# A change to a kernel

A Trainium2 kernel in Tile. Each change is traced through the code before it is run; then its result is given, and at the end why.

## The inputs

From the reference program:

~~~python
D_MODEL = 2048
BATCH = 1
SEQ = 256
DEPTH = 1
MLA_HEADS = 8
MLA_Q_RANK = 512
MLA_KV_RANK = 256
MLA_NOPE_DIM = 128
MLA_ROPE_DIM = 64
MLA_QK_DIM = MLA_NOPE_DIM + MLA_ROPE_DIM
MLA_V_DIM = 128
MLA_WIDTH = MLA_HEADS * MLA_V_DIM
ROPE_THETA = 10000.0
Q_BLOCK = 128
NEG_INF = -1e30
GLA_HEADS = 4
GLA_VALUE_DIM = D_MODEL // 2
GLA_KEY_DIM = GLA_VALUE_DIM // 2
GLA_HEAD_K = GLA_KEY_DIM // GLA_HEADS
GLA_HEAD_V = GLA_VALUE_DIM // GLA_HEADS
GLA_GATE_RANK = 16
GLA_GATE_TAU = 16.0
GLA_CHUNK = 64
MIX_WIDTH = MLA_WIDTH + GLA_VALUE_DIM
IN_SPLITS = (MLA_Q_RANK, MLA_KV_RANK, MLA_ROPE_DIM,
             GLA_KEY_DIM, GLA_KEY_DIM, GLA_VALUE_DIM, GLA_GATE_RANK, GLA_VALUE_DIM)
IN_COLS = sum(IN_SPLITS)
D_FF = -(-8 * D_MODEL // (3 * 256)) * 256
N_MOD = 6
RMS_EPS = 1e-6
N_META = 16
HEAD_DIM = 128
FOX_HEADS = 6
FOX_W = FOX_HEADS * HEAD_DIM
DIFF_HEADS = 4
DIFF_QK = 64
DIFF_V = 128
DIFF_W = DIFF_HEADS * DIFF_V
CONV_CH = 768
CONV_WIDTH = 31
D_FF_2 = 5632
O_FQ = 0
def setup_inputs(seed=0):
    out = dict(first_inputs(seed))
    for name, value in second_inputs(seed + 1).items():
        if name != "x":
            out[name + "_2"] = value
    return out
def setup_inputs(seed=0):
    import zlib
    import numpy as np
    out = dict(_drawn_inputs(seed))
    spreads = {}
    factors = {'g_pre_mix': 2.675,
     'g_post_mix': 3.994,
     'g_q': 8.0,
     'g_kv': 5.933,
     'g_gla': 13.775,
     'g_pre_ffn': 4.081,
     'g_post_ffn': 16.978,
     'b_f_2': 48.255,
     'lam_q1_2': 200.0,
     'lam_k1_2': 4.9,
     'lam_q2_2': 33.472,
     'lam_k2_2': 20.035,
     'g_sub_2': 53.874,
     'b_dw_2': 22.354,
     'ln_b_2': 119.866,
     'ln_g_2': 44.708,
     'g_pre_mix_2': 3.128,
     'g_post_mix_2': 12.417,
     'g_pre_ffn_2': 3.314,
     'g_post_ffn_2': 14.428}
    for name, (base, spread) in spreads.items():
        noise = np.random.default_rng([zlib.crc32(name.encode()), seed]).standard_normal(out[name].shape)
        drawn = base * np.exp(spread * noise) if base else spread * noise
        out[name] = __import__('jax').numpy.asarray(drawn.astype(out[name].dtype))
    for name, factor in factors.items():
        out[name] = (out[name] * factor).astype(out[name].dtype)
    return out
~~~

## The kernel

This version passes the check below. Parts that the changes do not touch are left out, as marked.

~~~python
import math
from collections import deque
from contextlib import ExitStack, contextmanager
import numpy as np
import concourse.bacc as bacc
import concourse.bass as bass
import concourse.tile as tile
from concourse import mybir
from concourse.bass_utils import run_bass_kernel_spmd
F32 = mybir.dt.float32
F32R = mybir.dt.float32r
BF16 = mybir.dt.bfloat16
I32 = mybir.dt.int32
U32 = mybir.dt.uint32
AF = mybir.ActivationFunctionType
ALU = mybir.AluOpType
AX = mybir.AxisListType
PSUM = bass.MemoryType.PSUM
T = 256
D = 2048
KT = 16
NM = 16
L = T + NM
HQ = L - 14
FF = 44
PE_ADA = (2, 4, 3)
CHUNKS = ((0, 2), (2, 6), (6, 10), (10, 14), (14, 16))
PARTS = ((0, 15), (15, 15), (30, 14))
NEG = -1.0e30
TWO_PI_7 = (6.25, 0.03271484375, 0.000469207763671875, 1.2516975402832031e-06,
            3.958120942115784e-09, 1.0231815394945443e-11, 2.1538326678737072e-14)
TWO_PI_12 = (6.28125, 0.0019350051879882812, 3.019813448190689e-07)
MAGIC = 12582912.0
INV_FREQ = np.array([
    0x3f800000, 0x3f3ff911, 0x3f0ff59a, 0x3ed7e89b, 0x3ea1e89b, 0x3e72d423, 0x3e361887, 0x3e088d77,
    0x3dcccccd, 0x3d99940d, 0x3d6655c2, 0x3d2cba15, 0x3d0186e3, 0x3cc2434f, 0x3c91ad39, 0x3c5a7bf2,
    0x3c23d70a, 0x3bf5b9b0, 0x3bb8449c, 0x3b8a2e77, 0x3b4f3e38, 0x3b1b690d, 0x3ae91528, 0x3aaec98e,
    0x3a83126f, 0x3a44948c, 0x3a136a16, 0x39dd1725, 0x39a5cb60, 0x3978a815, 0x393a7753, 0x390bd472,
], np.uint32).view(np.float32)
COLS = {}
_n = 0
for _name, _w in (
    ("b_ada", 96), ("g_pre_mix", 16), ("g_post_mix", 16), ("g_pre_ffn", 16), ("g_post_ffn", 16),
    ("g_q", 4), ("g_kv", 2),
    ("g_pre_mix_2", 16), ("g_post_mix_2", 16), ("g_pre_ffn_2", 16), ("g_post_ffn_2", 16),
    ("g_sub_2", 1), ("w_dw_2", 186), ("b_dw_2", 6), ("ln_g_2", 6), ("ln_b_2", 6), ("w_ffn_conv_2", 132),
    ("inv_freq", 1), ("c", 16), ("rope_sign", 1),
):
    COLS[_name] = (_n, _w)
    _n += _w
NCOLS = _n
KC = {n: i * 128 for i, n in enumerate(("ident", "tri", "swap", "dup", "swapdup", "mask"))}
TILES2 = ([("ff", 0)] + [(k, i) for i in range(6) for k in ("ca", "cg")]
          + [(k, i) for i in range(4) for k in ("dq", "dk", "dv")]
          + [(k, i) for i in range(6) for k in ("fq", "fk", "fv")])
ORDER1 = list(range(8, 16)) + list(range(8))
ORDER2 = list(range(10, 16)) + list(range(6, 10)) + list(range(6))
def pipe(items, stages, every=1):
    n = len(items)
    for t in range((n - 1) * every + len(stages)):
        for s in reversed(range(len(stages))):
            i, rest = divmod(t - s, every)
            if rest == 0 and 0 <= i < n:
                stages[s](items[i])
        yield
class Sides:
    def __init__(self):
        self.q = deque()
    def add(self, gen):
        self.q.append(gen)
    def pump(self, n=1):
        while n and self.q:
            try:
                next(self.q[0])
                n -= 1
            except StopIteration:
                self.q.popleft()
    def drain(self):
        while self.q:
            self.pump(1)
class Kernel:
    RAW, PIECES = 4, 3
    def __init__(self, nc, tc, ctx, I, out, dbg=None):
        self.nc, self.tc, self.I, self.out, self.dbg = nc, tc, I, out, dbg
        pool = lambda name, bufs, **kw: ctx.enter_context(tc.tile_pool(name=name, bufs=bufs, **kw))
# ... lines 86 to 91 left out
        self.pp = pool("psum", 8, space=PSUM)
        self.raw_pools = {"raw": (pool("raw", self.RAW), self.RAW)}
        self.n = 0
        self.items, self.next_dma, self.next_item = [], 0, 0
        self.used, self.raws, self.cur = {}, {}, None
        self.ready = deque()
# ... lines 98 to 103 left out
    def nm(self, s):
        self.n += 1
        return f"{s}_{self.n}"
    @contextmanager
    def phase(self, h2=0, h1=0, f=False, raw=0, own=None):
        old = {k: getattr(self, k, None) for k in ("p2", "p1", "fp", "pc")}
        with ExitStack() as st:
            pool = lambda name, bufs: st.enter_context(self.tc.tile_pool(name=self.nm(name), bufs=bufs))
# ... lines 112 to 117 left out
            if h1:
                self.p1 = pool("heap1", h1)
            if raw:
                self.raw_pools[own or "rawx"] = (pool("rawx", raw), raw)
                self.issue_dma()
            yield
        for k, v in old.items():
            setattr(self, k, v)
        if raw:
            del self.raw_pools[own or "rawx"]
    def h2(self, shape, dt=F32, s="h2"):
        return self.p2.tile(shape, dt, tag="h2", name=self.nm(s))
    def hid(self):
        if self.yp:
            return self.ytile()
        return self.h2([128, 2, T], F32R, s="hid")
    def hh(self, shape, dt=F32R, s="hh"):
        return self.hp.tile(shape, dt, tag="hh", name=self.nm(s))
    def h1(self, shape, dt=F32, s="h1"):
        return self.p1.tile(shape, dt, tag="h1", name=self.nm(s))
    def sm(self, shape, dt=F32, s="sm"):
        return self.sp.tile(shape, dt, tag="sm", name=self.nm(s))
    def const(self, shape, dt=F32, s="c", pool=None):
        return (pool or self.cp).tile(shape, dt, name=self.nm(s), tag=self.nm(s))
    def own(self, shape, dt=F32, s="own"):
        return self.const(shape, dt, s, self.pc)
    def ps(self, s="ps"):
        return self.pp.tile([128, 512], F32, tag="ps", name=self.nm(s))
    def col(self, name, i=0, n=1):
        o, w = COLS[name]
        return self.cols[:, o + i:o + i + n]
    def add_w(self, ap, pieces, pool="raw"):
        self.items.append(("w", ap, pieces, pool))
    def ada_item(self, v, j, pool="raw"):
        if v in PE_ADA:
            return ("rows", self.I["w_ada_rows"][PE_ADA.index(v), j], (v, j), pool)
        return ("ada", self.I["w_ada"][v, j], (v, j), pool)
    def issue_dma(self):
        while self.next_dma < min(len(self.items), self.dma_limit):
            j = self.next_dma
            _, ap, _, key = self.items[j]
            if key not in self.raw_pools:
                return
            pool, bufs = self.raw_pools[key]
            if self.used.get(key, 0) >= bufs:
                return
            self.used[key] = self.used.get(key, 0) + 1
            self.next_dma += 1
            n = ap.shape[1]
            raw = pool.tile([128, 2048], F32, tag="raw", name=self.nm("raw"))
            self.nc.sync.dma_start(raw[:, :n], ap)
            self.raws[j] = raw
    def split_next(self):
        nc = self.nc
        while self.cur is None:
            if self.next_item == len(self.items):
                return False
            j = self.next_item
            self.next_item += 1
            kind, ap, info, key = self.items[j]
            raw = self.raws.pop(j)
            if kind == "ada":
                self.gemv(raw, *info)
                self.used[key] -= 1
                self.issue_dma()
            elif kind == "rows":
                self.ready.append((raw, info, key))
            else:
                self.cur = [raw, list(info), 0, key]
        raw, left, o, key = self.cur
        n = left.pop(0)
        hi = self.wp.tile([128, 1024], F32R, tag="whi", name=self.nm("whi"))
        lo = self.wp.tile([128, 1024], F32R, tag="wlo", name=self.nm("wlo"))
        nc.scalar.copy(hi[:, :n], raw[:, o:o + n])
        nc.vector.tensor_tensor(out=lo[:, :n], in0=raw[:, o:o + n], in1=hi[:, :n].bitcast(F32), op=ALU.subtract)
        self.cur[2] = o + n
        if not left:
            self.cur = None
            self.used[key] -= 1
            self.issue_dma()
        self.ready.append((hi, lo, n))
        self.n_ready += 1
        return True
    def fill(self):
        while self.n_ready < self.PIECES - 1 and self.split_next():
            pass
    def take(self):
        self.rows()
        p = self.ready.popleft()
        self.n_ready -= 1
        self.fill()
        self.take_no += 1
        if self.pending_ada and self.take_no >= self.ada_due:
            self.finish_ada()
        return p
    def rows(self):
        while self.ready and isinstance(self.ready[0][1], tuple):
            raw, (v, j), key = self.ready.popleft()
            if j == 0:
                self.pa = self.ps("pa")
            for g in range(4):
                self.nc.tensor.matmul(self.pa[32 * g:32 * g + 32, :], self.c32[:, j, :],
                                      raw[:, 512 * g:512 * g + 512], start=(j == 0), stop=(j == 15),
                                      skip_group_check=True)
            self.used[key] -= 1
            self.issue_dma()
            if j == 15:
                self.nc.scalar.copy(self.arows, self.pa)
                def fin(c=v * 16):
                    ps = self.ps("pa2")
                    for i in range(4):
                        self.nc.tensor.matmul(ps[:, i:16:4], self.arows[:, i * 128:i * 128 + 128],
                                              self.ident[:, 0:128:32], start=(i == 0), stop=True,
                                              skip_group_check=True)
                    self.nc.vector.tensor_tensor(out=self.ada[:, c:c + 16], in0=ps[:, 0:16],
                                                 in1=self.col("b_ada", c, 16), op=ALU.add)
                self.pending_ada = fin
                self.ada_due = self.take_no + 2
    def finish_ada(self):
        if self.pending_ada:
            self.pending_ada()
            self.pending_ada = None
    def gemv_first(self):
        while self.items[self.next_item][0] == "ada":
            _, _, info, key = self.items[self.next_item]
            self.gemv(self.raws.pop(self.next_item), *info)
            self.next_item += 1
            self.used[key] -= 1
            self.issue_dma()
    def flush(self):
        d, self.deferred = self.deferred, []
        for f in d:
            f()
    def gemv(self, raw, v, j):
        c = v * 16 + j
        self.nc.vector.scalar_tensor_tensor(out=raw, in0=raw, scalar=1.0, in1=self.csilu, op0=ALU.mult,
                                            op1=ALU.mult, accum_out=self.ada[:, c:c + 1])
        if self.startup:
            self.ada_bias(c, 1)
            if v == 0:
                self.group_ready(j)
        elif j == 15:
            self.ada_bias(v * 16, 16)
            if v == 5:
                self.nc.vector.tensor_tensor(out=self.mod2, in0=self.ada[:, 80:96],
                                             in1=self.col("g_post_ffn", 0, 16), op=ALU.mult)
    def ada_bias(self, c, n):
        a = self.ada[:, c:c + n]
        self.nc.vector.tensor_tensor(out=a, in0=a, in1=self.col("b_ada", c, n), op=ALU.add)
    def mm3(self, ps, whi, wlo, xhi, xlo, start, stop, share=False):
        mm = self.nc.tensor.matmul
        mm(ps, whi, xhi, start=start, stop=False, skip_group_check=share)
        mm(ps, whi, xlo, start=False, stop=False, skip_group_check=share)
        mm(ps, wlo, xhi, start=False, stop=stop, skip_group_check=share)
    def split_hi_lo(self, dst, src, W, eng=None):
        self.nc.scalar.copy(dst[:, 0, :W], src)
        self.nc.vector.tensor_tensor(out=dst[:, 1, :W], in0=src, in1=dst[:, 0, :W].bitcast(F32), op=ALU.subtract)
    def rstd_from(self, ps, W, n, eps, out=None):
        nc = self.nc
        r = self.h1([128, W], s="rstd") if out is None else out
        nc.scalar.activation(r, ps, AF.Sqrt, scale=1.0 / n, bias=self.eps[eps])
        nc.vector.reciprocal(r, r)
        return r
    def plan(self):
        I = self.I
        self.prog = []
        rest, base = [], 0
        for c, (k0, k1) in enumerate(CHUNKS):
            slots = 2 * (k1 - k0)
            done = 0
            def share(i):
                nonlocal done
                while done < len(rest) * (i + 1) // slots:
                    done += 1
                    self.put_g2(rest[done - 1])
            for k in range(k0, k1):
                self.items.append(self.ada_item(1, k, "start"))
                share(2 * (k - k0))
                self.items.append(self.ada_item(0, k, "start"))
                share(2 * (k - k0) + 1)
                self.add_w(I["w_g1"][k], (896,))
                self.prog.append(("g1", k))
            n = 3 * (k1 - k0) // 2
            rest = [(c, i, base + i) for i in range(n)]
            base += n
        self.n_main = len(self.prog)
        lo = len(self.items)
        for it in rest:
            self.put_g2(it)
        self.add_w(I["w_uk"], (1024, 1024))
        self.add_w(I["w_uv"], (1024, 1024))
        for j in range(4):
            self.add_w(I["w_uq"][j], (768, 768))
        for n in range(16):
            self.add_w(I["w_out"][n], (1024, 1024))
        self.mix_ada(lo, len(self.items) - 1, (2, 4, 3))
        n = len(self.items)
        self.ffn_items("")
        self.mix_ada(n + 2, n + 28, (5,))
        for i in range(21):
            for c in range(2):
                self.add_w(I["w_in2"][i, c], (1024, 1024))
        self.add_w(I["w_in2_last"], (1024, 1024))
        for n in range(KT):
            self.add_w(I["w_out2"][n], (1024, 1024))
        self.ffn_items("2")
    def put_g2(self, it):
        c, i, j = it
        self.add_w(self.I["w_g2"][j], (1024, 1024))
        self.prog += [("g2", c, 2 * i), ("g2", c, 2 * i + 1)]
    def mix_ada(self, lo, hi, vs):
        adas = [self.ada_item(v, j) for v in vs for j in range(16)]
        n = hi - lo
        out = []
        done = 0
        for i, it in enumerate(self.items[lo:hi]):
            out.append(it)
            want = (i + 1) * len(adas) // n
            out += adas[done:want]
            done = want
        self.items[lo:hi] = out
    def setup(self):
        nc, I = self.nc, self.I
        nc.sync.dma_start(self.csilu, I["c"].partition_broadcast(128))
        self.x = self.bp.tile([128, KT, L], F32, name="xres", tag="xres")
        self.cols = self.const([128, NCOLS], s="cols")
        nc.scalar.dma_start(self.cols, I["cols"])
        nc.vector.memset(self.c32, 0.0)
        self.ones = self.const([128, 128], s="ones")
        nc.vector.memset(self.ones, 1.0)
        self.eps = {}
        for e in (1e-6, 1e-5):
            t = self.const([128, 1], s="eps")
            nc.vector.memset(t, e)
            self.eps[e] = t
        self.halfpi = self.const([128, 1], s="halfpi")
        nc.vector.memset(self.halfpi, math.pi / 2)
        self.ada = self.const([128, 96], s="ada")
        nc.scalar.activation(self.csilu, self.csilu, AF.Silu)
        nc.scalar.activation(self.c32[:, :, 0], self.col("c", 0, 16), AF.Silu)
    def load_x(self):
        for g in range(4):
            self.nc.sync.dma_start(self.x[:, 4 * g:4 * g + 4, NM:L], self.I["x"][:, 4 * g:4 * g + 4, :])
    def load_consts(self):
        nc, I = self.nc, self.I
        nc.scalar.dma_start(self.pos_i, I["positions"].partition_broadcast(128))
        kc = self.const([128, 6 * 128], s="kc")
        nc.scalar.dma_start(kc, I["kc"])
        k = lambda n: kc[:, KC[n]:KC[n] + 128]
        self.ident, self.tri, self.swap, self.dup, self.swapdup = (
            k("ident"), k("tri"), k("swap"), k("dup"), k("swapdup"))
        self.bf = self.const([128, 1], s="bf")
        nc.scalar.dma_start(self.bf[0:6, :], I["b_f_2"])
# ... lines 371 to 376 left out
    def rope_tables(self):
        nc = self.nc
        v = nc.vector
        self.cos, self.sin = self.cs[:, 0], self.cs[:, 1]
        v.tensor_copy(self.identb, self.ident)
        v.tensor_copy(self.maskb, self.mask)
        yield
# ... lines 384 to 387 left out
        yield
        v.tensor_scalar(out=r, in0=r, scalar1=self.col("inv_freq"), scalar2=None, op0=ALU.mult)
        yield
        v.tensor_scalar(out=k0, in0=r, scalar1=1.0 / (2 * math.pi), scalar2=None, op0=ALU.mult)
# ... lines 392 to 419 left out
        yield
        v.tensor_scalar(out=self.sin, in0=self.sin, scalar1=self.col("rope_sign"), scalar2=None, op0=ALU.mult)
        yield
    def block1(self):
# ... lines 424 to 426 left out
        with self.phase(own="mix1"):
# ... lines 428 to 433 left out
            self.cs = self.own([128, 2, T], s="cs")
            with self.phase(h1=12, raw=3, own="start"):
                self.load_x()
                self.pos_i = self.h1([128, T], I32, s="posi")
# ... lines 438 to 442 left out
                self.early = []
                self.group_ready = self.early.append
                self.gemv_first()
                st = self.ps("st")
                for k in range(KT):
                    sq = self.h1([128, W], s="sq")
                    nc.scalar.activation(sq, x[:, k, NM:L], AF.Square)
                    nc.tensor.matmul(st[:, :W], self.ones, sq, start=(k == 0), stop=(k == KT - 1))
                rstd = self.rstd_from(st[:, :W], W, D, 1e-6)
                self.h = [None] * KT
                gs = self.own([128, 16], s="gs")
                def group_ready(k):
                    nc.vector.scalar_tensor_tensor(out=gs[:, k:k + 1], in0=self.ada[:, 16 + k:17 + k], scalar=1.0,
                                                   in1=self.col("g_pre_mix", k), op0=ALU.add, op1=ALU.mult)
                    self.h[k] = self.make_h(x[:, k, NM:L], rstd, gs[:, k:k + 1], W, self.ada[:, k:k + 1])
                for k in self.early:
                    group_ready(k)
# ... lines 460 to 490 left out
    def step(self, it):
        hi, lo, n = self.take()
# ... lines 493 to 500 left out
        _, c, p = it
        k0, k1 = CHUNKS[c]
        g, q = divmod(p, (k1 - k0) // 2)
        if q == 0:
            self.g2 = [self.ps("g2") for _ in range(2)]
        for b in range(2):
            ps = self.g2[b]
            for j in range(2):
                k = k0 + 2 * q + j
                h = self.h[k]
                first, last = k == k0, k == k1 - 1
                if g < 2:
                    for t in range(2):
                        w = slice(j * 512 + (2 * b + t) * 128, j * 512 + (2 * b + t) * 128 + 128)
                        self.mm3(ps[:, t * 256:t * 256 + 256], hi[:, w], lo[:, w], h[:, 0, :T], h[:, 1, :T],
                                 start=(first and t == 0), stop=last, share=True)
                else:
                    mm = self.nc.tensor.matmul
                    w = slice(j * 512, j * 512 + 512)
                    t = slice(b * 128, b * 128 + 128)
                    mm(ps, h[:, 0, t], hi[:, w], start=first, stop=False)
                    mm(ps, h[:, 0, t], lo[:, w], start=False, stop=False)
                    mm(ps, h[:, 1, t], hi[:, w], start=False, stop=last)
            if last:
                self.gather(c, g, b, ps)
    def gather(self, c, g, b, ps):
        nc = self.nc
        t = self.vr[2 * g - 4 + b] if g >= 2 else self.kq[:, 4 * g + 2 * b:4 * g + 2 * b + 2].rearrange(
            "p a b -> p (a b)")
        if c == 0:
            nc.scalar.copy(t, ps)
        else:
            nc.vector.tensor_tensor(out=t, in0=ps, in1=t, op=ALU.add)
        if c == len(CHUNKS) - 1 and g >= 4:
            nc.scalar.activation(t, t, AF.Silu)
            g2 = self.ggla.unsqueeze(1).to_broadcast([128, 2, 256])
            t3 = t.rearrange("p (a b) -> p a b", a=2)
            nc.vector.tensor_tensor(out=t3, in0=t3, in1=g2, op=ALU.mult)
    def make_h(self, xk, rstd, gcol, W, shift=None, heap=False):
        nc = self.nc
        t = self.h1([128, W], s="hx")
        nc.vector.scalar_tensor_tensor(out=t, in0=xk, scalar=gcol, in1=rstd, op0=ALU.mult, op1=ALU.mult)
        h = (self.h2 if heap else self.hh)([128, 2, L], F32R, s="h")
        if shift is None:
            self.split_hi_lo(h, t, W)
        else:
            nc.scalar.activation(h[:, 0, :W], t, AF.Identity, bias=shift)
            nc.vector.scalar_tensor_tensor(out=h[:, 1, :W], in0=t, scalar=shift, in1=h[:, 0, :W].bitcast(F32),
                                           op0=ALU.add, op1=ALU.subtract)
        return h
    def ntile(self, ps, hs, W):
        k = 0
        nk = len(hs)
        while k < nk:
            hi, lo, n = self.take()
            for j in range(n // 128):
                c = slice(j * 128, j * 128 + 128)
                self.mm3(ps, hi[:, c], lo[:, c], hs[k][:, 0, :W], hs[k][:, 1, :W], start=(k == 0), stop=(k == nk - 1))
                k += 1
    def ntile2(self, outs, hs, W, offs, pump=None, lead=None):
        m = len(outs)
        if lead:
            next(lead)
# ... lines 564 to 577 left out
    def mla_pre(self):
        nc = self.nc
        W = T
        tiles = []
        for i in range(3):
            t = self.h2([128, 512], s="cqraw")
            (nc.vector.tensor_copy if i % 2 else nc.scalar.copy)(t, self.g1[i])
            tiles.append(t)
        raw = [tiles[i // 2][:, (i % 2) * 256:(i % 2) * 256 + 256] for i in range(6)]
        self.cq, self.ckv = [], []
        res = []
        for lo, hi, nfeat in ((0, 4, 512), (4, 6, 256)):
            st = self.ps("cst")
            for i in range(lo, hi):
                sq = self.h1([128, W], s="sq")
                nc.scalar.activation(sq, raw[i], AF.Square)
                nc.tensor.matmul(st[:, :W], self.ones, sq, start=(i == lo), stop=(i == hi - 1))
            res.append((lo, hi, nfeat, st))
        yield
        for lo, hi, nfeat, st in res:
            rstd = self.rstd_from(st[:, :W], W, nfeat, 1e-6)
            for i in range(lo, hi):
                g = self.col("g_q", i) if lo == 0 else self.col("g_kv", i - 4)
                h = self.make_h(raw[i], rstd, g, W, heap=True)
                (self.cq if lo == 0 else self.ckv).append(h)
            yield
    def m_uk(self, sides):
# ... lines 605 to 620 left out
    def m_uv(self, sides):
# ... lines 622 to 635 left out
        for b in range(2):
            for c in range(2):
                v = self.h2([128, 512], s="vm")
                (nc.scalar.copy if c else nc.vector.tensor_copy)(v, pss[b][c])
                self.vm[b][c] = v
    def m_uq(self, sides, j):
        nc = self.nc
        for n in range(3):
# ... lines 644 to 651 left out
            if n < 2:
                t = self.tmp[:, 2 * j + n]
                nc.scalar.copy(t, ps[:, :T])
                self.qn[2 * j + n] = t
            else:
                t = self.h1([128, T], s="q")
                nc.scalar.copy(t, ps[:, :T])
                t1 = self.h1([128, T], s="qc")
                nc.vector.tensor_tensor(out=t1, in0=t, in1=self.cos, op=ALU.mult)
                def fin(t=t, t1=t1):
                    p = self.ps("sw")
                    nc.tensor.matmul(p[:, :T], self.swap, t, start=True, stop=True)
                    nc.vector.tensor_tensor(out=t, in0=p[:, :T], in1=self.sin, op=ALU.mult)
                    nc.vector.tensor_tensor(out=t1, in0=t1, in1=t, op=ALU.add)
                    self.qr[j] = t1
                self.deferred.append(fin)
            sides.pump(1)
            if n == 0:
                self.flush()
    def gate(self):
# ... lines 672 to 682 left out
        for b in range(2):
            z = self.ps("z")
            nc.tensor.matmul(z, self.kra[64:81, b * 128:b * 128 + 128], self.wgu[64:81, :], start=True, stop=True)
            zs.append(z)
        self.loga = []
        ts = []
# ... lines 689 to 701 left out
    def gla(self):
# ... lines 703 to 708 left out
        S = {}
# ... lines 710 to 724 left out
        def st1(h):
            d = S[h]
            eb, enb, ek = d["eb"], d["enb"], d["ek"]
            nc.vector.scalar_tensor_tensor(out=eb, in0=self.qg[h], scalar=dks, in1=eb, op0=ALU.mult, op1=ALU.mult)
            nc.vector.tensor_tensor(out=enb, in0=self.kg[h], in1=enb, op=ALU.mult)
            nc.vector.tensor_tensor(out=ek[:, 0:192], in0=self.kg[h][:, 0:192], in1=ek[:, 0:192], op=ALU.mult)
            d["qd"] = eb
# ... lines 732 to 746 left out
        def vslice(n, h):
            p = slice((n % 2) * 64, (n % 2) * 64 + 64)
            return self.vr[(h // 2) * 2 + n // 2][p, (h % 2) * 256:(h % 2) * 256 + 256]
# ... lines 750 to 787 left out
    def gla_out(self):
        nc = self.nc
        S = {}
        def s0(h):
            og = self.gla_o[h]
            for b in range(2):
                s = slice(b * 256, b * 256 + 256)
                nc.vector.tensor_tensor(out=og[:, s], in0=og[:, s],
                                        in1=self.vr[4 + (h // 2) * 2 + b][:, (h % 2) * 256:(h % 2) * 256 + 256], op=ALU.mult)
        def s1(h):
            og = self.gla_o.pop(h)
            ps = self.ps("gt")
            for v in range(2):
                for b in range(2):
                    nc.tensor.transpose(ps[:, v * 256 + b * 128:v * 256 + b * 128 + 128],
                                        og[:, b * 256 + v * 128:b * 256 + v * 128 + 128], self.ident)
            for v in range(2):
                t = self.hh([128, 2, L], F32R, s="o")
                self.split_hi_lo(t, ps[:, v * 256:v * 256 + 256], T)
                self.o[8 + 2 * h + v] = t
        yield from pipe(range(4), [s0, s1])
    def mla(self):
        nc = self.nc
        sc = 192 ** -0.5
        mm = nc.tensor.matmul
        S = {}
        def st0(h):
            ps = self.ps("sc")
            r = slice((h % 2) * 64, (h % 2) * 64 + 64)
            qn, kn, qr, kr = self.qn[h], self.kn.pop(h), self.qr[h // 2], self.krot
            mm(ps[:, 0:128], qn[:, 0:128], kn[:, 0:128], start=True, stop=False)
            mm(ps[:, 0:128], qr[r, 0:128], kr[r, 0:128], start=False, stop=False)
            mm(ps[:, 0:128], self.identb, self.maskb, start=False, stop=True)
            mm(ps[:, 128:384], qn[:, 128:256], kn, start=True, stop=False)
            mm(ps[:, 128:384], qr[r, 128:256], kr[r, :], start=False, stop=False)
            mm(ps[:, 256:384], self.identb, self.maskb, start=False, stop=True)
            S[h] = dict(ps=ps)
        def st1(h):
            ps = S[h].pop("ps")
            S[h]["p"] = self.softmax(ps, ((0, 128), (128, 384)), sc)
        def st2(h):
            p = S[h].pop("p")
            pt = self.ps("pt")
            for i in range(3):
                nc.tensor.transpose(pt[:, i * 128:i * 128 + 128], p[:, i * 128:i * 128 + 128], self.ident)
            t = self.h2([128, 384], s="pT")
            nc.scalar.copy(t, pt[:, 0:384])
            S[h]["pT"] = t
        def st3(h):
            pT = S.pop(h)["pT"]
            ps = self.ps("pv")
            c = slice((h % 4) * 128, (h % 4) * 128 + 128)
            mm(ps[:, 0:256], self.vm[0][h // 4][:, c], pT[:, 0:256], start=True, stop=False)
            mm(ps[:, 128:256], self.vm[1][h // 4][:, c], pT[:, 256:384], start=False, stop=True)
            t = self.hh([128, 2, L], F32R, s="o")
            self.split_hi_lo(t, ps[:, :T], T)
            self.o[h] = t
# ... lines 845 to 869 left out
    def out_proj_a(self, sides, src, W):
        order = ORDER1 if W == T else ORDER2
        self.pss = [self.ps("o") for _ in range(4)]
        self.half(src, order[:8], W, True, sides)
        for s in sides:
            s.drain()
# ... lines 876 to 889 left out
    def out_proj_b(self, src, W, gain):
        order = ORDER1 if W == T else ORDER2
        self.f = self.fp.tile([128, KT, HQ], F32, name=self.nm("f"), tag="f")
        self.gain = gain
        self.half(src, order[8:], W, False)
        hs = [src[i] for i in order]
        for n in range(4, KT):
            ps = self.ps("o")
            self.ntile(ps[:, :W], hs, W)
            self.evac_f(ps, n, W, True, True)
    def evac_f(self, ps, n, W, first, last):
        nc = self.nc
        f = self.f[:, n, :W]
# ... lines 903 to 917 left out
    def post_norm(self, W):
        st = self.ps("st")
        self.nc.tensor.matmul(st[:, :W], self.ones, self.ssq, start=True, stop=True)
        return self.rstd_from(st[:, :W], W, D, 1e-6)
    def add_residual(self, k, W, off, rstd):
        nc = self.nc
        f = self.f[:, k:k + 2, :W]
        x = self.x[:, k:k + 2, off:off + W]
        nc.vector.tensor_tensor(out=f, in0=f, in1=rstd.unsqueeze(1).to_broadcast([128, 2, W]), op=ALU.mult)
        nc.vector.tensor_tensor(out=x, in0=x, in1=f, op=ALU.add)
    def residual(self, W, off, stats, gain, shift=None):
# ... lines 929 to 933 left out
        sqs = []
        def sums(last):
            while len(sqs) > last:
                k, sq = sqs.pop(0)
                nc.tensor.matmul(st[:, :Wx], self.ones, sq, start=(k == 0), stop=(k == KT - 1))
# ... lines 939 to 958 left out
    def final(self):
        rstd = self.post_norm(T)
        for k in range(0, KT, 2):
            self.add_residual(k, T, NM, rstd)
            self.nc.sync.dma_start(self.out[:, k:k + 2, :], self.x[:, k:k + 2, NM:L])
    def ffn_items(self, pre):
        I = self.I
        for j0, nj in PARTS:
            for j in range(j0, j0 + nj):
                for c in range(2):
                    self.add_w(I[f"gu{pre}"][j, c], (1024, 1024))
            for n in range(KT):
                a = (nj + 1) // 2 * 128
                self.add_w(I[f"down{pre}"][PARTS.index((j0, nj))][n], (a, nj * 128 - a))
    def ffn_core(self, conv, gain, lead):
        nc = self.nc
        WG = WU = HQ
        d = HQ - T
        if conv:
            WU = T
        for pi, (j0, nj) in enumerate(PARTS):
            hid = []
            pend = []
            def finish():
                for v in pend:
                    t = self.hid()
                    self.split_hi_lo(t, v, T)
                    hid.append(t)
                pend.clear()
# ... lines 988 to 1013 left out
            while j < j0 + nj:
# ... lines 1015 to 1017 left out
                if j == 0:
                    self.f = self.fp.tile([128, KT, HQ], F32, name=self.nm("f"), tag="f")
# ... lines 1020 to 1031 left out
    def ytile(self):
        return self.yp.tile([128, 2, L], F32R, tag="y", name=self.nm("y"))
    def dump(self, name, ap):
        if self.dbg is not None and name in self.dbg:
            self.nc.sync.dma_start(self.dbg[name], ap)
    def in_proj2_first(self, lead):
        self.first = [self.ps("p2") for _ in range(4)]
        self.ntile2(self.first, self.h, [L] * 4, [0] * 4, lead=lead)
# ... lines 1040 to 1044 left out
        def pump():
            tick[0] += 1
            if tick[0] % 2:
                self.sa.pump(1)
            self.sb.pump(1)
# ... lines 1050 to 1066 left out
        ps = self.ps("p2")
# ... lines 1068 to 1142 left out
    def forget(self, t):
        nc = self.nc
        v = nc.vector
        P = slice(0, 6)
# ... lines 1147 to 1164 left out
    def conv(self, i, u):
        nc = self.nc
        y = self.tmpc[i] if hasattr(self, "tmpc") else None
        if i == 0:
            self.tmpc = [self.h1([128, HQ], s="cv") for _ in range(6)]
            y = self.tmpc[0]
        w = lambda k: self.col("w_dw_2", i * 31 + k)
        nc.vector.tensor_scalar(out=y, in0=u[:, 0:HQ], scalar1=w(0), scalar2=None, op0=ALU.mult)
        for k in range(1, 31):
            nc.vector.scalar_tensor_tensor(out=y, in0=u[:, k:k + HQ], scalar=w(k), in1=y, op0=ALU.mult, op1=ALU.add)
            if k % 6 == 0:
                yield
        nc.vector.tensor_scalar(out=y, in0=y, scalar1=self.col("b_dw_2", i), scalar2=None, op0=ALU.add)
    def conv_norm(self):
        nc = self.nc
        ys = self.tmpc
        st = self.ps("mu")
        for i in range(6):
            nc.tensor.matmul(st[:, :HQ], self.ones, ys[i], start=(i == 0), stop=(i == 5))
        mu = self.h1([128, HQ], s="mu")
        nc.scalar.activation(mu, st[:, :HQ], AF.Copy, scale=1.0 / 768)
        yield
        st = self.ps("var")
        for i in range(6):
            nc.vector.tensor_tensor(out=ys[i], in0=ys[i], in1=mu, op=ALU.subtract)
            sq = self.h1([128, HQ], s="sq")
            nc.scalar.activation(sq, ys[i], AF.Square)
            nc.tensor.matmul(st[:, :HQ], self.ones, sq, start=(i == 0), stop=(i == 5))
            if i % 2:
                yield
        rstd = self.rstd_from(st[:, :HQ], HQ, 768, 1e-6)
        yield
        for i in range(6):
            nc.vector.scalar_tensor_tensor(out=ys[i], in0=ys[i], scalar=self.col("ln_g_2", i), in1=rstd,
                                           op0=ALU.mult, op1=ALU.mult)
        for i in range(6):
            nc.scalar.activation(ys[i], ys[i], AF.Silu, bias=self.col("ln_b_2", i))
        yield
        for i in range(6):
# ... lines 1204 to 1208 left out
    def fox(self, h):
        nc = self.nc
        mm = nc.tensor.matmul
        q, k, v = self.u["fq", h], self.u["fk", h], self.u["fv", h]
        e = self.ident[0:6, h:h + 1]
        ps = self.ps("fs")
        for b, (a, n) in enumerate(((0, 144), (144, 272))):
# ... lines 1216 to 1235 left out
    def p_transpose(self, p):
        nc = self.nc
        pt, pm = self.ps("pt"), self.ps("pm")
        tr = nc.tensor.transpose
        tr(pt[:, 0:128], p[:, 16:144], self.ident)
        tr(pt[:, 128:256], p[:, 160:288], self.ident)
        tr(pt[:, 256:384], p[:, 288:416], self.ident)
        tr(pm[0:16, 0:128], p[:, 0:16], self.ident)
        tr(pm[0:16, 128:256], p[:, 144:160], self.ident)
        t = self.h2([128, 384], s="pT")
        m = self.h1([128, 256], s="pm")
# ... lines 1247 to 1249 left out
    def fox_pv(self, h, v, pT, pm):
        nc = self.nc
        mm = nc.tensor.matmul
        ps = self.ps("fo")
        mm(ps[:, 2:258], v[:, 0], pT[:, 0:256], start=True, stop=False)
        mm(ps[:, 2:258], v[0:16, 2], pm[0:16, :], start=False, stop=False)
        mm(ps[:, 130:258], v[:, 1], pT[:, 256:384], start=False, stop=True)
        t = self.ytile()
        nc.scalar.copy(t[:, 0, 2:HQ], ps[:, 2:HQ])
        nc.vector.tensor_tensor(out=t[:, 1, 2:HQ], in0=ps[:, 2:HQ], in1=t[:, 0, 2:HQ].bitcast(F32),
                                op=ALU.subtract)
        self.y[h] = t
# ... lines 1262 to 1275 left out
    def fox_halo(self):
        nc = self.nc
        mm = nc.tensor.matmul
# ... lines 1279 to 1283 left out
        for h in range(6):
            nc.tensor.transpose(pt[0:16, 2 * h:2 * h + 2], p[0:2, h, :], self.ident[0:2, 0:2])
        pT = self.sm([128, 12], s="hpT")
        nc.vector.tensor_copy(pT[0:16, :], pt[0:16, 0:12])
# ... lines 1288 to 1297 left out
    def diff(self):
        nc = self.nc
        v = nc.vector
        mm = nc.tensor.matmul
        sc = 64 ** -0.5
        S = {}
        yb = [self.h2([128, 4, 128], s="yd") for _ in range(2)]
        yh = self.h2([128, 4, 128], s="ydh")
        def st0(h):
            q, k = self.u["dq", h], self.u["dk", h]
            pss = []
            for m in range(2):
                r = slice(m * 64, m * 64 + 64)
                ps = self.ps("dsc")
                for b, (a, n) in enumerate(((0, 144), (144, 272))):
                    mm(ps[:, a:a + n], q[r, 2 + 128 * b:130 + 128 * b], k[r, 0:n], start=True, stop=False)
                    mm(ps[:, a + n - 128:a + n], self.identb, self.maskb, start=False, stop=True)
                pss.append(ps)
            S[h] = pss
        def st1(h):
# ... lines 1318 to 1327 left out
            for m in range(2):
                p = self.h2([128, 512], s="p")
                for i, (a, b) in enumerate(segs):
                    j = 2 * m + i
                    nc.scalar.activation(p[:, a:b], pss[m][:, a:b], AF.Exp, scale=sc, bias=mx[:, j:j + 1],
                                         accum_out=l[:, j:j + 1])
                ps2.append(p)
            v.reciprocal(l, l)
            v.tensor_scalar(out=l[:, 2:4], in0=l[:, 2:4], scalar1=self.lam, scalar2=None, op0=ALU.mult)
# ... lines 1337 to 1342 left out
        def st2(h):
            S[h] = self.p_transpose(S[h])
        def st3(h):
            pT, pm = S.pop(h)
            vn = self.u["dv", h]
            ps = self.ps("do")
            for b in range(2):
                o = ps[:, b * 128:b * 128 + 128]
                mm(o, pm[0:16, b * 128:b * 128 + 128], vn[0:16, 2], start=True, stop=False)
                mm(o, pT[:, b * 128:b * 128 + 128], vn[:, 0], start=False, stop=(b == 0))
                if b:
                    mm(o, pT[:, 256:384], vn[:, 1], start=False, stop=True)
            for b in range(2):
                (nc.scalar.copy if b else v.tensor_copy)(yb[b][:, h], ps[:, b * 128:b * 128 + 128])
        yield from pipe(range(4), [st0, st1, st2, st3])
        pm_ = []
        for m in range(2):
            ps = self.ps("dhs")
            r = slice(m * 64, m * 64 + 64)
            for h in range(4):
                o = ps[0:2, h * 16:h * 16 + 16]
                mm(o, self.u["dq", h][r, 0:2], self.u["dk", h][r, 0:16], start=True, stop=False)
                mm(o, self.identb[0:16, 14:16], self.maskb[0:16, 0:16], start=False, stop=True)
            pm_.append(ps)
        yield
        (p1, l1), (p2, l2) = [self.small_softmax(ps, 4, sc) for ps in pm_]
# ... lines 1369 to 1375 left out
        for h in range(4):
            nc.tensor.transpose(pt[0:16, 2 * h:2 * h + 2], p1[0:2, h, :], self.ident[0:2, 0:2])
        pT = self.sm([128, 8], s="hpT")
        v.tensor_copy(pT[0:16, :], pt[0:16, 0:8])
# ... lines 1380 to 1411 left out
        for h in range(4):
            ps = self.ps("dT")
            nc.tensor.transpose(ps[:, 0:2], yh[0:2, h], self.ident[0:2, 0:2])
            nc.tensor.transpose(ps[:, 2:130], yb[0][:, h], self.ident)
            nc.tensor.transpose(ps[:, 130:258], yb[1][:, h], self.ident)
            t = self.ytile()
            nc.scalar.activation(t[:, 0, :HQ], ps[:, :HQ], AF.Copy, scale=self.gsub)
# ... lines 1419 to 1422 left out
    def run(self):
# ... lines 1424 to 1429 left out
        with self.tc.tile_pool(name="csilu", bufs=1) as cs:
            self.csilu = cs.tile([128, D], F32, name="csilu", tag="csilu")
            self.c32 = cs.tile([128, 16, 32], F32, name="c32", tag="c32")
            self.arows = cs.tile([128, 512], F32, name="arows", tag="arows")
# ... lines 1434 to 1436 left out
            with self.phase(f=True):
                with self.phase(h1=12):
                    v.tensor_tensor(out=mod, in0=self.ada[:, 32:48], in1=self.col("g_post_mix", 0, 16), op=ALU.mult)
                    self.out_proj_b(self.o, T, at(mod))
                    self.o = None
                with self.phase(h2=16, h1=12):
                    v.scalar_tensor_tensor(out=gf, in0=self.ada[:, 64:80], scalar=1.0,
                                           in1=self.col("g_pre_ffn", 0, 16), op0=ALU.add, op1=ALU.mult)
                    shift = self.const([128, 2, 16], F32R, s="shift")
                    self.split_hi_lo(shift, self.ada[:, 48:64], 16)
                    self.ffn_core(False, at(mod2), self.residual(T, NM, (T, NM), at(gf), shift))
                with self.phase(h1=12):
                    self.dump("x1", self.x)
                    self.in_proj2_first(self.residual(T, NM, (L, 0), lambda k: self.col("g_pre_mix_2", k)))
                    self.dump("x2", self.x)
        with self.tc.tile_pool(name="y", bufs=16) as self.yp:
# ... lines 1453 to 1456 left out
            with self.phase(f=True, h1=14):
                g = lambda n: (lambda k: self.col(n, k))
                self.out_proj_b(self.y, HQ, g("g_post_mix_2"))
                self.y = None
                self.ffn_core(True, g("g_post_ffn_2"), self.residual(HQ, 14, (HQ, 14), g("g_pre_ffn_2")))
                self.dump("h2a", self.x)
                self.final()
def tiles_of(w, k_order=None):
    K, N = w.shape
    t = w.reshape(K // 128, 128, N // 128, 128).transpose(2, 1, 0, 3)
    return t if k_order is None else t[:, :, k_order]
def cols_of(v):
    return v.reshape(-1, 128).T
def out_layout(w, order):
    t = tiles_of(w, order)
    r = t.reshape(16, 128, 16 * 128).copy()
    half = t[0:4].reshape(4, 128, 2, 8, 128)
    for h in range(2):
        for c in range(2):
            r[2 * h + c] = half[2 * c:2 * c + 2, :, h].transpose(1, 0, 2, 3).reshape(128, 2048)
    return r
def pair_layout(ts):
    m = len(ts)
    t = np.stack(ts, 2)
    return t.reshape(128, m, 2048).transpose(1, 0, 2)
def ffn_layout(p, gate, up, down):
    g, u = tiles_of(gate), tiles_of(up)
    d = tiles_of(down)
    gu = [pair_layout([g[0], u[0], g[1], u[1]]).reshape(2, 2, 128, 2048)]
    gu += [pair_layout([g[j], u[j]])[None] for j in range(2, FF)]
    out = {f"gu{p}": np.concatenate(gu)}
    for i, (j0, nj) in enumerate(PARTS):
        out[f"down{p}_{i}"] = d[:, :, j0:j0 + nj].reshape(16, 128, nj * 128)
    return out
def layouts(i):
    f = np.float32
    a = {}
    a["x"] = i["x"][0].T.reshape(16, 128, 256).transpose(1, 0, 2)
    a["meta"] = i["meta_tokens_2"].T.reshape(16, 128, 16).transpose(1, 0, 2)
    a["c"] = i["c"]
    a["positions"] = i["positions"]
    a["w_ada"] = i["w_ada"][0].T.reshape(6, 16, 128, 2048)
    a["w_ada_rows"] = i["w_ada"][0].reshape(16, 128, 6, 2048).transpose(2, 0, 1, 3)[list(PE_ADA)]
    w = i["w_in"][0]
    cq, ckv, kr, qg, kg, vg, ag, rg = np.split(w, np.cumsum((512, 256, 64, 512, 512, 1024, 16)), axis=1)
    a["w_g1"] = np.concatenate([cq, ckv, kr, ag, ag, ag, ag], 1).reshape(16, 128, 896)
    g2 = np.concatenate([qg, kg, vg, rg], 1).reshape(16, 128, 6, 512)
    a["w_g2"] = np.concatenate([g2[k0:k1].transpose(2, 0, 1, 3).reshape(-1, 128, 512) for k0, k1 in CHUNKS]
                               ).reshape(24, 4, 128, 512).transpose(0, 2, 1, 3).reshape(24, 128, 2048)
    a["w_uk"] = tiles_of(i["w_uk"][0]).transpose(1, 0, 2, 3).reshape(128, 2048)
    a["w_uv"] = i["w_uv"][0].reshape(2, 128, 1024).transpose(1, 0, 2).reshape(128, 2048)
    uq = i["w_uq"][0].reshape(512, 8, 192)
    uqs = []
    for j in range(4):
        rope = np.concatenate([uq[:, 2 * j, 128:], uq[:, 2 * j + 1, 128:]], 1)
        t = tiles_of(np.concatenate([uq[:, 2 * j, :128], uq[:, 2 * j + 1, :128], rope], 1))
        uqs.append(t.transpose(1, 0, 2, 3).reshape(128, 1536))
    a["w_uq"] = np.stack(uqs)
    a["w_out"] = out_layout(i["w_out"][0], ORDER1)
    a.update(ffn_layout("", i["w_ffn_gate"][0], i["w_ffn_up"][0], i["w_ffn_down"][0]))
    w = i["w_in_2"][0]
    base = dict(fq=0, fk=768, fv=1536, dq=2310, dk=2822, dv=3334, ca=3846, cg=4614)
    ts = []
    for k, n in TILES2:
        if k == "ff":
            c = w[:, 2304:2310]
            c = np.concatenate([c] * 21 + [c[:, :2]], 1)
        else:
            c = w[:, base[k] + 128 * n:base[k] + 128 * n + 128]
        ts.append(tiles_of(c)[0])
    w2 = [pair_layout(ts[0:4]).reshape(2, 2, 128, 2048)]
    a["w_in2"] = np.concatenate(w2 + [pair_layout(ts[n:n + 2])[None] for n in range(4, 42, 2)])
    a["w_in2_last"] = ts[42].reshape(128, 2048)
    a["w_out2"] = out_layout(i["w_out_2"][0], ORDER2)
    a.update(ffn_layout("2", i["w_gate_2"][0], i["w_up_2"][0], i["w_down_2"][0]))
    cols = np.zeros((128, NCOLS), f)
    def put(name, v):
        o, n = COLS[name]
        cols[:, o:o + n] = v.reshape(128, n)
    for n in ("b_ada", "g_pre_mix", "g_post_mix", "g_pre_ffn", "g_post_ffn", "g_q", "g_kv", "g_pre_mix_2",
              "g_post_mix_2", "g_pre_ffn_2", "g_post_ffn_2", "g_sub_2", "b_dw_2", "ln_g_2", "ln_b_2"):
        put(n, cols_of(i[n][0]))
    put("w_dw_2", i["w_dw_2"][0].reshape(31, 6, 128).transpose(2, 1, 0))
    put("w_ffn_conv_2", i["w_ffn_conv_2"][0].reshape(3, FF, 128).transpose(2, 1, 0))
    put("c", cols_of(i["c"][0]))
    put("inv_freq", np.tile(INV_FREQ, 4))
    put("rope_sign", np.tile(np.repeat(np.array([-1, 1], f), 32), 2))
# ... lines 1544 to 1551 left out
    kc[:, 5] = np.where(p[None] <= p[:, None], f(0), f(NEG))
    a["kc"] = kc.reshape(128, 768)
    a["wgu"] = np.concatenate([i["w_gate_up"][0], i["b_gate"]], 0)
    a["g_gla"] = i["g_gla"]
    a["b_f_2"] = i["b_f_2"].reshape(6, 1)
    a["lam"] = np.concatenate([i["lam_q1_2"], i["lam_k1_2"], i["lam_q2_2"], i["lam_k2_2"]], 1)
    return {k: np.ascontiguousarray(v) for k, v in a.items()}
def build(nc, arrays, dbg=None):
    I = {}
    for name, v in arrays.items():
        I[name] = nc.dram_tensor(f"in_{name}", list(v.shape), mybir.dt.from_np(v.dtype), kind="ExternalInput").ap()
    for p in ("", "2"):
        I[f"down{p}"] = [I[f"down{p}_{k}"] for k in range(len(PARTS))]
    out = nc.dram_tensor("out_0", [128, KT, T], F32, kind="ExternalOutput").ap()
    if dbg is not None:
        dbg = {k: nc.dram_tensor(k, list(s), F32, kind="ExternalOutput").ap() for k, s in dbg.items()}
    with tile.TileContext(nc) as tc, ExitStack() as ctx, tc.manual_schedule():
        Kernel(nc, tc, ctx, I, out, dbg).run()
def kernel(**inputs):
    arrays = layouts({k: np.asarray(v) for k, v in inputs.items()})
    nc = bacc.Bacc("TRN2", target_bir_lowering=False, num_devices=1)
    build(nc, arrays)
    r = run_bass_kernel_spmd(nc, [{f"in_{k}": v for k, v in arrays.items()}], core_ids=[0])
    o = r.results[0]["out_0"]
    return np.ascontiguousarray(o.transpose(2, 1, 0).reshape(1, T, D))
~~~

## The check

Each version is built for the chip and then run in the instruction-level simulator with its race detector on. The run must end, and the outputs must be finite and agree with the reference within bounds. A version can fail by a data race, a semaphore race, a deadlock, NaN or inf, wrong values, a read of memory that it has not written, or a refusal by the build. The simulator fills memory that was never written with NaN and refuses most reads of bytes that still belong to an earlier tile. Tile gives a tile its slot at its first write; tiles of one tag take their slots in the order in which the code first writes them, while other ready work may be reordered; a deadlock over slots is found when the kernel is built. The race detector takes semaphore waits and drains, with what follows from them, as order. Queue order serves between TensorE's matmuls and transposes, except in the row-tile case below; on another engine it does not order a compute instruction's write after an earlier compute instruction's read, whatever the distance. It also counts as data races, when nothing orders them, two engines on one PSUM bank and 32-partition quadrant, reads included; two matmuls from different row tiles of one tiling mode into one bank and quadrant; and two Pool instructions in which different Q7 cores both read or both write the same 16 partitions, the cores being counted from each operand's start partition. A wait on an engine's compute instruction covers its earlier compute instructions. Most reads of SBUF or PSUM bytes last written under another tensor's name are refused, padding included.

## Change 1, to the kernel above

~~~diff
--- before.py
+++ after.py
@@ -23,8 +23,8 @@
 L = T + NM
 HQ = L - 14
 FF = 44
-PE_ADA = (2, 4, 3)
-CHUNKS = ((0, 2), (2, 6), (6, 10), (10, 14), (14, 16))
+PE_ADA = (4, 3)
+CHUNKS = ((0, 2), (2, 6), (6, 10), (10, 16))
 PARTS = ((0, 15), (15, 15), (30, 14))
 NEG = -1.0e30
 TWO_PI_7 = (6.25, 0.03271484375, 0.000469207763671875, 1.2516975402832031e-06,
@@ -211,26 +211,28 @@
             self.finish_ada()
         return p
     def rows(self):
+        mm = self.nc.tensor.matmul
         while self.ready and isinstance(self.ready[0][1], tuple):
             raw, (v, j), key = self.ready.popleft()
+            last = j == (15 if v > 0 else 3)
             if j == 0:
                 self.pa = self.ps("pa")
             for g in range(4):
-                self.nc.tensor.matmul(self.pa[32 * g:32 * g + 32, :], self.c32[:, j, :],
-                                      raw[:, 512 * g:512 * g + 512], start=(j == 0), stop=(j == 15),
-                                      skip_group_check=True)
+                mm(self.pa[32 * g:32 * g + 32, :], self.c32[:, j if v > 0 else 4 * j + g, :],
+                   raw[:, 512 * g:512 * g + 512], start=(j == 0), stop=last, skip_group_check=True)
             self.used[key] -= 1
             self.issue_dma()
-            if j == 15:
+            if last:
                 self.nc.scalar.copy(self.arows, self.pa)
-                def fin(c=v * 16):
+                def fin(v=v):
                     ps = self.ps("pa2")
+                    n, c = (4, v * 16) if v > 0 else (1, -4 * v)
                     for i in range(4):
-                        self.nc.tensor.matmul(ps[:, i:16:4], self.arows[:, i * 128:i * 128 + 128],
-                                              self.ident[:, 0:128:32], start=(i == 0), stop=True,
-                                              skip_group_check=True)
-                    self.nc.vector.tensor_tensor(out=self.ada[:, c:c + 16], in0=ps[:, 0:16],
-                                                 in1=self.col("b_ada", c, 16), op=ALU.add)
+                        mm(ps[:, i:4 * n:4], self.arows[:, i * 128:i * 128 + 128],
+                           self.ident[:, 0:128:32] if v > 0 else self.ones[:, 0:1],
+                           start=(i == 0), stop=True, skip_group_check=True)
+                    self.nc.vector.tensor_tensor(out=self.ada[:, c:c + 4 * n], in0=ps[:, 0:4 * n],
+                                                 in1=self.col("b_ada", c, 4 * n), op=ALU.add)
                 self.pending_ada = fin
                 self.ada_due = self.take_no + 2
     def finish_ada(self):
@@ -254,7 +256,7 @@
                                             op1=ALU.mult, accum_out=self.ada[:, c:c + 1])
         if self.startup:
             self.ada_bias(c, 1)
-            if v == 0:
+            if v == 0 or j >= 8:
                 self.group_ready(j)
         elif j == 15:
             self.ada_bias(v * 16, 16)
@@ -293,7 +295,11 @@
             for k in range(k0, k1):
                 self.items.append(self.ada_item(1, k, "start"))
                 share(2 * (k - k0))
-                self.items.append(self.ada_item(0, k, "start"))
+                if k < 8:
+                    self.items.append(self.ada_item(0, k, "start"))
+                if 4 <= k < 12:
+                    q, i = divmod(k + 4, 4)
+                    self.items.append(("rows", I["w_shift"][q - 2, i], (-q, i), "start"))
                 share(2 * (k - k0) + 1)
                 self.add_w(I["w_g1"][k], (896,))
                 self.prog.append(("g1", k))
@@ -310,10 +316,14 @@
             self.add_w(I["w_uq"][j], (768, 768))
         for n in range(16):
             self.add_w(I["w_out"][n], (1024, 1024))
-        self.mix_ada(lo, len(self.items) - 1, (2, 4, 3))
+        both = [self.ada_item(v, j) for j in range(16) for v in (2, 4)]
+        both += [self.ada_item(3, j) for j in range(16)]
+        late = len(self.items) - 14
+        self.spread(late, len(self.items) - 1, both[36:])
+        self.spread(lo, late, both[:36])
         n = len(self.items)
         self.ffn_items("")
-        self.mix_ada(n + 2, n + 28, (5,))
+        self.spread(n + 2, n + 28, [self.ada_item(5, j) for j in range(16)])
         for i in range(21):
             for c in range(2):
                 self.add_w(I["w_in2"][i, c], (1024, 1024))
@@ -325,8 +335,7 @@
         c, i, j = it
         self.add_w(self.I["w_g2"][j], (1024, 1024))
         self.prog += [("g2", c, 2 * i), ("g2", c, 2 * i + 1)]
-    def mix_ada(self, lo, hi, vs):
-        adas = [self.ada_item(v, j) for v in vs for j in range(16)]
+    def spread(self, lo, hi, adas):
         n = hi - lo
         out = []
         done = 0
@@ -1496,6 +1505,7 @@
     a["c"] = i["c"]
     a["positions"] = i["positions"]
     a["w_ada"] = i["w_ada"][0].T.reshape(6, 16, 128, 2048)
+    a["w_shift"] = i["w_ada"][0][:, 1024:2048].reshape(4, 4, 128, 2, 512).transpose(3, 0, 2, 1, 4).reshape(2, 4, 128, 2048)
     a["w_ada_rows"] = i["w_ada"][0].reshape(16, 128, 6, 2048).transpose(2, 0, 1, 3)[list(PE_ADA)]
     w = i["w_in"][0]
     cq, ckv, kr, qg, kg, vg, ag, rg = np.split(w, np.cumsum((512, 256, 64, 512, 512, 1024, 16)), axis=1)
~~~

### Trace

1. The diff in order.
   - `PE_ADA = (4, 3)`: v=2 leaves the "rows" path for the VectorE gemv. `CHUNKS` goes from five chunks to four.
   - `rows`: shift items with v=-2 or -3 have four trips instead of 16. They touch bank tile `pa`, `c32`, `arows`, `ones` and `ada[:, c:c+4*n]`.
   - `gemv`: `group_ready(j)` now also fires on v=1 items with j >= 8.
   - `plan`: v=0 gemv items remain for k < 8, and "rows" items from `w_shift` join the "start" pool for 4 <= k < 12.
   - `mix_ada` becomes `spread`, with explicit lists.
   - `layouts`: new array `w_shift`.

2. Chunk counts. `n = 3 * (k1 - k0) // 2` gives 3, 6, 6, 9, which is 24 items and matches `w_g2`. For (10, 16), p runs 0..17 and `divmod(p, 3)` gives g 0..5 and q 0..2. The layout packs 6 groups of 6 tiles into 9 items. `gather` uses `len(CHUNKS) - 1` = 3. These agree.

3. Is the shift arithmetic right? For k=4, `divmod(8, 4)` = (2, 0); k=7 gives (2, 3); k=8 gives (3, 0); k=11 gives (3, 3). The items are `w_shift[0]` with v=-2 and `w_shift[1]` with v=-3, and `-4 * v` gives c = 8 and 12. The reshape `(4, 4, 128, 2, 512)` and transpose `(3, 0, 2, 1, 4)` put K tile 4i+g at `raw[:, 512*g:...]`, matched by `c32[:, 4 * j + g, :]`. Column 0 of `c32` is silu(c) and the other 31 are zero, so `pa` rows 0, 32, 64 and 96 hold four partial sums and the other rows hold zeros. The `ones[:, 0:1]` product sums them. `ps[:, i:4:4]` is one column for each i in 0..3. The values come out right.

4. Are those operands legal? `pa` is written in four 32-column tiles of one bank, each starting its own quadrant at j=0. The Trainium skill's PSUM page says groups in different quadrants of one bank are independent, and that `first_mm` clears only the quadrants written. In `pa2` only i=0 starts, and later columns find clear bits and overwrite. `arows` and `ones` are F32 in SBUF. Nothing here objects.

5. Can the "start" pool of 3 run dry, leaving `self.raws.pop(j)` without an entry? A rows item keeps its slot until `rows()`. `fill` stops at two pieces, and every rows item is separated from the next by at least one `w_g1` piece, so at most two are held. When `next_item == next_dma` nothing issued is unconsumed, so used <= 2 < 3 and the DMA has been issued. `dma_limit` is set in lines left out.

6. Late lists. `both` has 48 items; 36 go over 17 work items and 12 (v=3, j=4..15) over 13. The later span is spread first, so `late` stays a valid index. (2, 15) is index 30, emitted before `late`, and `mod` reads `ada[:, 32:48]` afterwards. (3, 15) sits before the last `w_out` item, whose two takes run the rows and then `fin`. If `startup` were still true at (2, 0), the bias would be added twice. That gemv falls in the fill of the first take after the main program; where the flag is cleared is in lines left out.

7. Who writes `ada[:, 8:12]` before `group_ready(8)` reads it? The printed `group_ready(k)` calls `make_h(..., self.ada[:, k:k + 1])`, whose ScalarE activation takes that column as `bias=shift`. Formerly `gemv(raw, 0, 8)` wrote it immediately before. Now only `fin` writes columns 8..15; `setup` does not memset `ada`.

8. Run the items. In chunk (6, 10), slots = 8 and rest = 6, so `6 * (i + 1) // 8` is 0, 1, 2, 3, 3, 4, 5, 6.
   - k=7: ada(1,7); g2 item 1; ada(0,7); rows(-2,3); g2 item 2 (pieces A, B); w_g1[7] (piece C).
   - k=8: ada(1,8); rows(-3,0); g2 item 3 (pieces D, E); w_g1[8].

   `PIECES - 1` = 2, so between takes two pieces wait.
   - Take A starts with `take_no` = N. The front is rows(-2,3), so `rows()` issues the last matmuls, copies `arows`, sets `pending_ada` and `ada_due = N + 2`. A is popped and `n_ready` is 1. `fill` makes C, and since `w_g1` has the single piece 896, `cur` is None. `take_no` becomes N+1, below the due value.
   - Take B: B is popped and `n_ready` is 1. `fill` calls `split_next`, whose next item is ada(1,8). `gemv` runs with `j >= 8` and calls `group_ready(8)`. It then queues rows(-3,0) and makes D. Only now does `take_no` become N+2 and `finish_ada` run.

   In `take`, `self.fill()` stands before the `ada_due` test, so `make_h` for k=8 is emitted ahead of `fin`.

9. Could rows(-2,3) have run in an earlier take? Before take A the front of `ready` is the preceding g2 item's piece, so the `while` in `rows` stops at once. Could dependency tracking hold the read back? The later write in `fin` becomes a write after that read, so tracking orders it behind; it cannot supply the value. Line order decides, and the read finds columns never written.

10. The second half repeats the pattern. In chunk (10, 16) the shares are `6 * (i + 1) // 12`. k=11 gives rows(-3,3), one g2 item of two pieces and w_g1[11], and k=12 opens with ada(1,12). The fill of the second take again calls `group_ready(12)` before the `fin` for columns 12..15.

11. One reservation: the assignment that replaces `self.early.append` after the early loop is in lines left out. The printed `group_ready` and the pre-change call, made inside gemv straight after its bias, show no deferral.

12. Weighing: counts, layout, bank use and slots hold. The bias column `ada[:, 8:9]` is read one emission step before its first write, on every schedule, so the first failure expected is a read of memory never written; the NaN it would carry comes only after that. The unseen assignment is the main way this forecast could be wrong.

Verdict before the run: it reads memory that it has not written, or goes out of bounds (chance of passing: 19 in 100).

### Result

The version read memory that it had not written, or went out of bounds.

~~~text
RuntimeError: Attempt to read data for sbuf tensor ada_19_101 (id: 19) accessed memory that's uninitialized
~~~

## Trying a fix

Step 8 found it: the uninitialized `ada_19_101` fits the `ada` tile, whose column 8 `group_ready(8)` reads inside `self.fill()` before `finish_ada` writes columns 8..11. Testing `ada_due` before `fill` supplies both `fin` writes in time, mending step 10's columns 12..15 too.

~~~diff
--- before.py
+++ after.py
@@ -206,8 +206,8 @@
         p = self.ready.popleft()
         self.n_ready -= 1
-        self.fill()
         self.take_no += 1
         if self.pending_ada and self.take_no >= self.ada_due:
             self.finish_ada()
+        self.fill()
         return p
     def rows(self):
~~~

Take B now emits `fin` before the fill that runs ada(1,8); ada(1,12) follows its `fin` likewise. `arows` is copied one take earlier, and `fin` still stands between the same two takes' matmuls, so PSUM use keeps its order. The remaining risks are hidden: `startup` at item (2, 0), bank counts and the assignment of `group_ready`, all in left-out lines. A pass is likelier than not. Chance of passing: 77 in 100.

The patched version passed the check.

The pass confirms the reordered `take`, not run on a chip. It cures the fault and keeps all of the change. The forecast's "`arows` is copied one take earlier" is false: the copy stays in `rows()`, and only `fin` moves ahead of the fill. The next piece's subtract is now emitted after `fin`'s add, for v=3 and v=4 too. Columns 12..15 got no run alone.

## Why change 1 failed

The deciding rule is that emission order fixes which write a read sees; by the printed code `setup` leaves `ada` unwritten. Before the change, `gemv` of v=0 wrote the column, added its bias and called `group_ready` itself. By the code a chip would be harmed too (not run): `h[8]` would be built on whatever bytes the column held, and the later write cannot repair it.

The trace in hindsight. Step 8 decided it: `self.fill()` precedes the `ada_due` test. Recounting the shares 0, 1, 2, 3, 3, 4, 5, 6 gives the same order, and step 10's count for k=12 holds as well.

Steps 5, 6 and 11 leaned on left-out lines: `dma_limit`, where `startup` is cleared, and the assignment that replaces `self.early.append`. The runs bear out step 11's reading that nothing defers the call, since moving the fill behind `finish_ada` removed the read of unwritten `ada`. The patched version keeps the printed lines behind the doubts in steps 5 and 6 and passed with them.

To carry over. When a value moves from a producer that wrote it on the spot to a deferred closure, count queue items and takes to the first consumer, including consumers that run inside the refill before the due test.
